# A change to a kernel

A Trainium2 kernel in raw Bass for eight cores. Each change is traced through the code before it is run; then its result is given, and at the end why.

## The inputs

From the reference program:

~~~python
D_MODEL = 1024
BATCH = 1
SEQ = 2048
DEPTH = 1
CHUNK = 64
CONV_WIDTH = 3
D_CONV = D_MODEL
CONV_GROUPS = 16
HEAD_DIM = 64
N_Q_HEADS = 16
N_KV_HEADS = 2
GQA_GROUP = N_Q_HEADS // N_KV_HEADS
D_ATTN = N_Q_HEADS * HEAD_DIM
D_KV = N_KV_HEADS * HEAD_DIM
WINDOW = 128
WINDOW_CHUNKS = WINDOW // CHUNK
RMS_EPS = 1e-6
NEG_INF = -1e30
SPLIT_SIZES = (D_CONV, D_CONV, D_CONV, D_CONV,
               D_ATTN, D_KV, D_KV, D_ATTN,
               D_MODEL, D_MODEL)
SPLIT_POINTS = tuple(int(v) for v in np.cumsum(SPLIT_SIZES)[:-1])
D_IN_PROJ = int(sum(SPLIT_SIZES))
kernel_name = "hybrid_shortconv_swa_sink_gated_merge"
_drawn_inputs = setup_inputs
def setup_inputs(seed: int = 0) -> dict:
    key = jax.random.key(seed)
    ks = jax.random.split(key, 10)
    x = jax.random.normal(ks[0], (BATCH, SEQ, D_MODEL), jnp.float32)
    norm_pre = 1.0 + 0.05 * jax.random.normal(ks[1], (DEPTH, D_MODEL), jnp.float32)
    w_in = jax.random.normal(ks[2], (DEPTH, D_MODEL, D_IN_PROJ), jnp.float32) * D_MODEL ** -0.5
    conv_w = jax.random.normal(ks[3], (DEPTH, CONV_WIDTH, D_CONV), jnp.float32) * CONV_WIDTH ** -0.5
    sinks = 0.5 * jax.random.normal(ks[4], (DEPTH, N_Q_HEADS), jnp.float32)
    w_proj_a = jax.random.normal(ks[5], (DEPTH, D_CONV, D_MODEL), jnp.float32) * D_CONV ** -0.5
    w_proj_b = jax.random.normal(ks[6], (DEPTH, D_ATTN, D_MODEL), jnp.float32) * D_ATTN ** -0.5
    w_out = jax.random.normal(ks[7], (DEPTH, D_MODEL, D_MODEL), jnp.float32) * D_MODEL ** -0.5
    norm_post = 1.0 + 0.05 * jax.random.normal(ks[8], (DEPTH, D_MODEL), jnp.float32)
    return {"x": x, "norm_pre": norm_pre, "w_in": w_in, "conv_w": conv_w, "sinks": sinks,
            "w_proj_a": w_proj_a, "w_proj_b": w_proj_b, "w_out": w_out, "norm_post": norm_post}
def setup_inputs(seed=0):
    import zlib
    import numpy as np
    out = dict(_drawn_inputs(seed))
    spreads = {}
    factors = {'sinks': 8.0}
    for name, (base, spread) in spreads.items():
        noise = np.random.default_rng([zlib.crc32(name.encode()), seed]).standard_normal(out[name].shape)
        drawn = base * np.exp(spread * noise) if base else spread * noise
        out[name] = __import__('jax').numpy.asarray(drawn.astype(out[name].dtype))
    for name, factor in factors.items():
        out[name] = (out[name] * factor).astype(out[name].dtype)
    return out
~~~

## The kernel

This version passes the check below. Parts that the changes do not touch are left out, as marked.

~~~python
from contextlib import ExitStack
import numpy as np
import concourse.bass as bass
from concourse import mybir
CORES = 8
P = 128
D = 1024
KT = D // P
SEQ = 2048
T = SEQ // CORES
NT = T // P
CHUNK = 64
NC = T // CHUNK
HALO = CHUNK
TH = HALO + T
HD = 64
NH = 16
GROUPS = 2
PAIRS = NH // 2
CW = 3
TC = T + CW - 1
SCALE = HD ** -0.5
EPS = 1e-6
NEG = -1e30
WIDE = 512
# ... lines 26 to 35 stand in the diff
    + [(kind, 0) for kind in ("q", "zb", "xa", "c", "za", "b")]
    + [(kind, 1) for kind in ("xa", "c", "za", "b", "q", "zb")]
    + [(kind, c) for c in range(NWIDE) for kind in ("ga", "pa")]
    + [(kind, c) for c in range(NWIDE) for kind in ("gb", "pb")]
)
TOKEN_MAJOR = ("ga", "pa", "gb", "pb")
JOBS, FIRST_JOB, PIECES = [], [], []
for chunk, (kind, at) in enumerate(CHUNKS):
# ... lines 44 to 51 stand in the diff
    else:
        JOBS += [(kind, at * 4 + n, first, n) for n in range(4)]
        PIECES += [chunk] * 4
FIRST_JOB.append(len(JOBS))
JOB = {(kind, tile): j for j, (kind, tile, _, _) in enumerate(JOBS)}
OUT_PIECE = len(PIECES)
# ... lines 58 to 77 stand in the diff
    ((2, 3, 4, 5, 6, 8, 9), (5, 6, 7, 8, 8, 10, 11), (8, 9, 10, 11, 11, 12, 13), (10, 11, 12, 13, 13, 14, 15))]
VALUE_STEPS = [tuple(PAIR_STEPS[s][-1] + n for n in (2, 4, 5)) for s in (1, 3)] + [
    (PAIR_STEPS[5][-1] + 1, PAIR_STEPS[5][-1] + 2, PAIR_STEPS[5][-1] + 3),
    (PAIR_STEPS[7][-1], PAIR_STEPS[7][-1] + 1, PAIR_STEPS[7][-1] + 2)]
SCORES_AFTER, MAX_AT, EXP_AT, SUM_AT, PROBS_AT, TURN_AFTER, TURNED_AT = (
# ... lines 83 to 102 stand in the diff
    ACT, ALU, AX = mybir.ActivationFunctionType, mybir.AluOpType, mybir.AxisListType
    def dram(name, shape, kind="ExternalInput"):
# ... lines 105 to 111 stand in the diff
    out = dram("out", [NT, P, D], kind="ExternalOutput")
    ctx = ExitStack()
    def sb(name, shape, dt=f32):
        return ctx.enter_context(nc.sbuf_tensor(name, shape, dt))
    def sem(name):
        return ctx.enter_context(nc.semaphore(name))
    w_raw = sb("w_raw", [P, RAW, PIECE])
    w_hi, w_lo = sb("w_hi", [P, RING, PIECE], f32r), sb("w_lo", [P, RING, PIECE], f32r)
    h_hi, h_lo = sb("h_hi", [P, KT, TH], f32r), sb("h_lo", [P, KT, TH], f32r)
    ua_hi, ua_lo = sb("ua_hi", [P, KT, T], f32r), sb("ua_lo", [P, KT, T], f32r)
    m_hi, m_lo = ua_hi, ua_lo
    ub_hi, ub_lo = sb("ub_hi", [P, KT, T], f32r), sb("ub_lo", [P, KT, T], f32r)
    queries = sb("queries", [P, 4, NC, P], f32r)
    keys = sb("keys", [P, GROUPS, 2, TH], f32r)
    v_hi, v_lo = sb("v_hi", [P, NC, P], f32r), sb("v_lo", [P, NC, P], f32r)
# ... lines 127 to 137 stand in the diff
    merged = stage[:, 0:NT * D].rearrange("p (t d) -> p t d", t=NT)
# ... lines 139 to 144 stand in the diff
    gpre = consts[:, 0:KT]
    taps = consts[:, KT:KT + CW * KT].rearrange("p (w k) -> p w k", w=CW)
# ... lines 147 to 171 stand in the diff
    bank_free = [sem(f"bank_free{n}") for n in range(8)]
    khi_ready, klo_ready, vT_done, vhi_ready, vlo_ready = map(
        sem, ("khi_ready", "klo_ready", "vT_done", "vhi_ready", "vlo_ready"))
    qhi_ready, tanh_ready, gate_ready = map(sem, ("qhi_ready", "tanh_ready", "gate_ready"))
    tap2_done, tap1_done, conv_done, gated_ready, tanh_normed = map(
        sem, ("tap2_done", "tap1_done", "conv_done", "gated_ready", "tanh_normed"))
    uahi_ready, ualo_ready = sem("uahi_ready"), sem("ualo_ready")
    scores_done, masked, max_ready, top_ready, negm_ready, exp_done = map(
        sem, ("scores_done", "masked", "max_ready", "top_ready", "negm_ready", "exp_done"))
    den_ready, rden_ready, probs_ready, pT_done, pthi_ready, ptlo_ready = map(
        sem, ("den_ready", "rden_ready", "probs_ready", "pT_done", "pthi_ready", "ptlo_ready"))
    values_done, attended, ubhi_ready, ublo_ready = map(sem, ("values_done", "attended", "ubhi_ready", "ublo_ready"))
    msum_ready, mT_done, mhi_ready, mlo_ready = map(sem, ("msum_ready", "mT_done", "mhi_ready", "mlo_ready"))
    rows_done, osq_done, oms_added, ors_ready, y_ready, res_added = map(
        sem, ("rows_done", "osq_done", "oms_added", "ors_ready", "y_ready", "res_added"))
    stored = sem("stored")
    def out_bank(t, begin, end):
        if (t, begin, end) == OUT_PARTS[-1]:
            return bank[:, SCORE_BANK, 0:end - begin]
        c = begin // WIDE
        return bank[:, OUT_BANK[t][c], begin - c * WIDE:end - c * WIDE]
    def f(ap):
        return ap.bitcast(f32)
    halves = (slice(0, PIECE // 2), slice(PIECE // 2, PIECE))
# ... lines 196 to 201 stand in the diff
    def frees(j):
        return bank_free[RELEASE[j][0]]
    def twice(ap):
        return ap.unsqueeze(1).to_broadcast([P, 2, ap.shape[1]])
    def piece_tile(ring, first, k, columns, wide=WIDE):
        per = PIECE // wide
        at = k % per * wide
        return ring[:, (first + k // per) % RING, at + columns.start:at + columns.stop]
    OUT_PARTS = [(0, 0, WIDE), (0, WIDE, D), (1, 0, WIDE), (1, WIDE, WIDE + WIDE // 2), (1, WIDE + WIDE // 2, D)]
    STORED_PARTS = [(t, begin, begin + WIDE) for t in range(NT) for begin in range(0, D, WIDE)]
    OUT_BANK = ((VALUE_BANK, VALUE_BANK + 1), (JOB_BANK[-4], JOB_BANK[-3]))
    values_bank = bank[:, VALUE_BANK:VALUE_BANK + 2, :].rearrange("p b (c g n) -> p (b c) g n", g=GROUPS, n=P)
    scores_bank = bank[:, SCORE_BANK, :].rearrange("p (c n) -> p c n", n=P)
    ctx.enter_context(nc.allow_non_contiguous_dma(reason="small constants, once"))
# ... lines 216 to 223 stand in the diff
                sp.dma_start(w_raw[:, p % RAW, :], pieces[p]).then_inc(raw_loaded[p % RAW], 16)
            for n, (begin, end) in enumerate(X_PARTS):
# ... lines 226 to 243 stand in the diff
                sp.dma_start(out[t][:, begin:end], x_rows[:, t, begin:end]).then_inc(stored, 16)
# ... lines 245 to 281 stand in the diff
                        pe.wait_ge(wlo_ready, first + k // 2 + 1)
                    mm = three(job_bank(j), [u[:, k, at + t * P:at + (t + 1) * P] for u in halves],
                               [piece_tile(w, first, k, slice(0, WIDE)) for w in (w_hi, w_lo)], k == 0, k == KT - 1)
                mm.then_inc(job_done, 1)
            def values_turned():
                pe.wait_ge(*drained(JOB["v", 0]))
                for c in range(NC):
                    mm = nc.tensor.transpose(bank[:, TURN_BANK, c * P:(c + 1) * P],
                                             v_turned[:, c * CHUNK:(c + 2) * CHUNK], ident[:, :])
                mm.then_inc(vT_done, 1)
            def scores(s):
# ... lines 293 to 298 left out
                for c in range(NC):
                    for part in range(2):
                        mm = nc.tensor.matmul(scores_bank[:, c, :], queries[:, s % 4, c, :],
# ... lines 302 to 304 left out
            def probs_turned(s):
# ... lines 306 to 310 left out
                for c in range(NC):
                    mm = nc.tensor.transpose(bank[:, TURN_BANK, c * P:(c + 1) * P], probs[:, s % 2, c, :], ident[:, :])
                mm.then_inc(pT_done, 1)
            def values(i):
                pe.wait_ge(ptlo_ready, 2 * i + 2)
# ... lines 316 to 323 stand in the diff
                mm.then_inc(values_done, 1)
            def merged_turned(c, t):
                n = c * NT + t
                pe.wait_ge(msum_ready, n + 1)
                if n >= 2:
                    pe.wait_ge(mlo_ready, n - 1)
                for k in range(4):
                    at = c * WIDE + k * P
# ... lines 332 to 337 stand in the diff
                    mm = nc.tensor.matmul(bank[:, SCORE_BANK, begin:end], x_rstd[:, n:n + 1].to_broadcast([P, P]),
                                          ident[:, 0:end - begin], start=True, stop=True)
                pe.wait_ge(twin_ready, 1)
                for n in range(2):
                    mm = nc.tensor.matmul(bank[:, SCORE_BANK, TH + n:TH + NC:2], twin[:, n, :], x_rstd[:, 0:NT],
                                          start=True, stop=True)
                mm.then_inc(rstd_spread, 1)
            pe.wait_ge(ident_ready, 1)
            for _ in range(WARM):
                nc.tensor.matmul(bank[:, TURN_BANK, 0:P], ident[:, :], ident[:, :], start=True, stop=True)
            for j, (kind, tile, first, n) in enumerate(JOBS):
# ... lines 349 to 359 stand in the diff
                    channel_job(j, slice(TH - TC, TH))
                elif kind in CHANNEL_MAJOR:
                    channel_job(j, slice(HALO, TH))
                elif kind in ("ga", "gb"):
                    token_job(j, first, n, (h_hi, h_lo), HALO)
                elif kind == "pa":
                    pe.wait_ge(ualo_ready, KT // 2)
# ... lines 367 to 382 left out
            def out_part(t, begin, end, half):
                c = begin // WIDE
                for k in range(half * 4, half * 4 + 4):
# ... lines 386 to 388 left out
                    at = k % 2 * WIDE - c * WIDE
                    cols = slice(at + begin, at + end)
                    mm = three(out_bank(t, begin, end), [m[:, k, t * P:(t + 1) * P] for m in (m_hi, m_lo)],
# ... lines 392 to 394 left out
            for j in (len(JOBS) - 4, len(JOBS) - 3):
                pe.wait_ge(*drained(j))
# ... lines 397 to 401 left out
            for t, begin, end in OUT_PARTS:
                if end - begin < WIDE:
                    out_part(t, begin, end, 0)
                out_part(t, begin, end, 1).then_inc(rows_done, 1)
# ... lines 406 to 420 stand in the diff
            def exponentials(s):
                act.wait_ge(negm_ready, s + 1)
                if s >= 2:
                    act.wait_ge(pT_done, s - 1)
                for c in range(NC):
                    A.activation(probs[:, s % 2, c, :], scores_bank[:, c, :], ACT.Exp, bias=negm[:, c:c + 1],
                                 scale=q_scale[:, c:c + 1], accum_out=esum[:, c:c + 1])
                A.activation(esink[:, :], negm[:, :], ACT.Exp, bias=sink[:, s:s + 1]).then_inc(exp_done, 1)
            def probabilities(s):
                act.wait_ge(rden_ready, s + 1)
                for c in range(NC):
                    i_ = A.activation(probs[:, s % 2, c, :], probs[:, s % 2, c, :], ACT.Copy, scale=rden[:, c:c + 1])
                i_.then_inc(probs_ready, 1)
            def probs_hi(s):
# ... lines 435 to 437 left out
                A.activation(pt_hi[:, s % 2, :, :].rearrange("p c n -> p (c n)"), bank[:, TURN_BANK, :],
                             ACT.Copy).then_inc(pthi_ready, 1)
            def ub_high(i):
                act.wait_ge(attended, i + 1)
                A.activation(ub_hi[:, 2 * i:2 * i + 2, :], gate_b[:, 2 * i:2 * i + 2, :], ACT.Copy,
                             scale=0.5).then_inc(ubhi_ready, 1)
            def merged_hi(c, t):
                n = c * NT + t
                act.wait_ge(mT_done, n + 1)
# ... lines 447 to 459 stand in the diff
                A.activation(half_rstd[:, :], x_rstd[:, :], ACT.Copy, scale=0.5)
                A.activation(rstd2[:, :], bank[:, SCORE_BANK, 0:TH], ACT.Square).then_inc(rstd2_ready, 1)
            def act_part(j, kind, tile):
                if DRAINED_WITH[j] != j:
                    return
                if kind == "k":
                    act.wait_ge(*drained(j))
                    for g in range(GROUPS):
                        for half in range(2):
                            i_ = A.activation(keys[half * HD:(half + 1) * HD, g, 0, :], k_normed[g * HD:(g + 1) * HD, :],
# ... lines 470 to 486 left out
                elif kind in ("ga", "gb"):
                    c, t = tile
                    act.wait_ge(job_done, j + 1)
                    if (kind, c) == ("ga", 0):
                        act.wait_ge(gated_ready, KT // 2)
                        act.wait_ge(gate_ready, KT)
                    else:
                        before, at = {("ga", 1): ("pa", 0), ("gb", 0): ("pa", 1), ("gb", 1): ("pb", 0)}[kind, c]
                        act.wait_ge(*drained(JOB[before, (at, t)]))
                    A.activation(tanh_wide[:, t, :], job_bank(j), ACT.Tanh, scale=half_rstd[:, t:t + 1]).then_inc(frees(j), 1)
                    if kind == "ga":
                        act.wait_ge(*drained(j))
# ... lines 499 to 516 stand in the diff
                    probs_hi(TURNED_AT[j])
                if j in UB_AT:
                    ub_high(UB_AT[j])
                if j == TURN_V_AFTER + 1:
                    act.wait_ge(vT_done, 1)
                    A.activation(v_hi[:, :, :].rearrange("p c n -> p (c n)"), bank[:, TURN_BANK, :],
                                 ACT.Copy).then_inc(vhi_ready, 1)
                before, at_before = JOBS[j - 1][0:2]
                if before == "c" and at_before % 2 == 1:
                    act.wait_ge(*drained(j - 1))
                    if at_before >= 4:
                        act.wait_ge(ualo_ready, (at_before - 4) // 2 + 1)
                    for i in (at_before - 1, at_before):
                        A.activation(conv[:, i % 4, :], cx[:, i % 4, CW - 1:], ACT.Copy,
                                     scale=taps[:, CW - 1, i:i + 1]).then_inc(tap2_done, 1)
# ... lines 532 to 555 left out
            for n, (t, begin, end) in enumerate(OUT_PARTS):
                act.wait_ge(rows_done, n + 1)
                A.activation(merged[:, t, begin:end], out_bank(t, begin, end), ACT.Square, scale=D ** -0.5,
                             accum_out=out_sq[:, n:n + 1]).then_inc(osq_done, 1)
# ... lines 560 to 574 stand in the diff
            def maxima(s, step):
                if step == 0:
                    dve.wait_ge(scores_done, s + 1)
                    V.tensor_scalar(scores_bank[:, 0, 0:CHUNK], scores_bank[:, 0, 0:CHUNK], halo_mask, None,
                                    ALU.add).then_inc(masked, 1)
                elif step == 1:
                    dve.wait_ge(masked, s + 1)
                    V.tensor_reduce(mx[:, :], scores_bank, AX.X, ALU.max).then_inc(max_ready, 1)
                elif step == 2:
                    dve.wait_ge(max_ready, s + 1)
                    V.tensor_tensor(top[:, :], mx[:, :], q_nscale[:, :], ALU.mult).then_inc(top_ready, 1)
# ... lines 586 to 599 left out
            def attend(i):
                dve.wait_ge(values_done, i + 1)
                dve.wait_ge(gate_ready, GATES.index(("zb", 2 * i + 1)) + 1)
                for g in range(GROUPS):
# ... lines 604 to 606 left out
                    i_ = V.tensor_tensor(gate, got, gate, ALU.mult)
# ... lines 608 to 612 left out
            def convolve(last):
# ... lines 614 to 617 left out
                for i in (last - 1, last):
                    dve.wait_ge(tap1_done, i + 1)
                    V.scalar_tensor_tensor(conv[:, i % 4, :], cx[:, i % 4, 0:T], taps[:, 0, i:i + 1], conv[:, i % 4, :],
                                           ALU.mult, ALU.add).then_inc(conv_done, 1)
            def ua_low(i):
                dve.wait_ge(uahi_ready, i // 2 + 1)
                V.scalar_tensor_tensor(ua_lo[:, i - 1:i + 1, :], conv[:, i % 4 - 1:i % 4 + 1, :], 0.5,
                                       f(ua_hi[:, i - 1:i + 1, :]), ALU.mult, ALU.subtract).then_inc(ualo_ready, 1)
            def merged_lo(c, t):
                n = c * NT + t
                dve.wait_ge(mhi_ready, n + 1)
                V.scalar_tensor_tensor(m_lo[:, c * 4:c * 4 + 4, t * P:(t + 1) * P],
                                       bank[:, SCORE_BANK + n % 2, :].rearrange("p (k n) -> p k n", n=P), 0.5,
                                       f(m_hi[:, c * 4:c * 4 + 4, t * P:(t + 1) * P]), ALU.mult,
# ... lines 632 to 638 stand in the diff
                n = JOBS[j][3]
                pair = slice(n - 1, n + 1)
                dve.wait_ge(job_done, j + 1)
                if kind == "v":
                    dve.wait_ge(rstd_ready, 1)
                    V.tensor_tensor(v_turned[:, :], job_bank(j)[:, 0:TH], rstd[:, :], ALU.mult).then_inc(frees(j), 1)
                elif kind == "k":
                    V.tensor_tensor(k_normed[:, :], job_bank(j)[:, 0:TH], rstd[:, :], ALU.mult).then_inc(frees(j), 1)
# ... lines 647 to 662 left out
                else:
                    c, t = tile
                    cols = slice(c * WIDE, (c + 1) * WIDE)
# ... lines 666 to 676 left out
            def second_part(j, kind, tile):
                if DRAINED_WITH[j] != j:
                    return
                if kind == "k":
                    dve.wait_ge(khi_ready, 1)
                    for g in range(GROUPS):
                        r = slice(g * HD, (g + 1) * HD)
                        for half in range(2):
                            i_ = V.tensor_tensor(keys[half * HD:(half + 1) * HD, g, 1, :], k_normed[r, :],
                                                 f(keys[r, g, 0, :]), ALU.subtract)
                    i_.then_inc(klo_ready, 1)
                elif kind == "q":
                    q = pair_banks(j, T).rearrange("p b (c n) -> p b c n", n=CHUNK)
                    for a in range(2):
                        r, cols = slice(a * HD, (a + 1) * HD), slice(a * CHUNK, (a + 1) * CHUNK)
                        pair = slice(tile % 4 - 1, tile % 4 + 1)
                        dve.wait_ge(qhi_ready, tile // 2 * 2 + a + 1)
                        i_ = V.tensor_tensor(queries[(1 - a) * HD:(2 - a) * HD, pair, :, cols], q[r],
# ... lines 695 to 702 left out
            def third_part(j, kind, tile):
# ... lines 704 to 708 left out
                V.tensor_tensor(conv[:, pair, :], conv[:, pair, :], gates[:, 2:4, :], ALU.mult).then_inc(gated_ready, 1)
            dve.wait_ge(consts_loaded, 16)
            V.tensor_scalar(nsink[:, :], sink, -1.0, None, ALU.mult).then_inc(nsink_ready, 1)
            dve.wait_ge(nsink_ready, 1)
            for k in range(KT):
# ... lines 714 to 721 stand in the diff
                if j in MAX_AT:
                    maxima(MAX_AT[j], 0)
                if j in SUM_AT:
                    sums(SUM_AT[j], 0)
                before = SPLIT_BESIDE.get(j - 1, [])
# ... lines 727 to 771 left out
            for n, (t, begin, end) in enumerate(OUT_PARTS):
                first = [part[0] for part in OUT_PARTS].index(t)
                last = n + 1 == len(OUT_PARTS) or OUT_PARTS[n + 1][0] != t
                dve.wait_ge(osq_done, n + 1)
                if n == first + 1:
                    V.tensor_scalar(out_ms[:, t:t + 1], out_sq[:, first:n], out_sq[:, n:n + 1], EPS, ALU.add,
                                    ALU.add).then_inc(oms_added, 1)
                elif n > first:
                    dve.wait_ge(oms_added, n - t - 1)
# ... lines 781 to 786 stand in the diff
                        if t_ == t:
                            V.scalar_tensor_tensor(x_rows[:, t, begin:end], y[:, t, begin:end], out_rstd[:, t:t + 1],
                                                   x_rows[:, t, begin:end], ALU.mult, ALU.add).then_inc(res_added, 1)
# ... lines 790 to 797 stand in the diff
                            pattern=[[-1, P]], channel_multiplier=1).then_inc(ident_ready, 1)
            pool.wait_ge(ident_ready, 1)
# ... lines 800 to 805 stand in the diff
                pool.wait_ge(oms_added, sum(part[0] <= t for part in OUT_PARTS) - t - 1)
                G.tensor_tensor(out_rstd[:, t:t + 1], out_ms[:, t:t + 1], mhalf[:, 0:1], ALU.pow).then_inc(ors_ready, 1)
    return nc
def lay_out(inputs):
    a = {name: np.asarray(value, dtype=np.float32) for name, value in inputs.items()}
# ... lines 811 to 819 left out
    def cut(w):
        per = PIECE // w.shape[1]
# ... lines 822 to 831 stand in the diff
    pieces = np.ascontiguousarray(np.stack(laid))
    def by_partition(vector):
        return vector.reshape(-1, P).T
    heads = a["sinks"][0].reshape(GROUPS, PAIRS // 2, 2).transpose(1, 0, 2).reshape(PAIRS, 2)
    vectors = [by_partition(a["norm_pre"][0])] + [by_partition(a["conv_w"][0, w]) for w in range(CW)]
    vectors.append(np.repeat(heads.T, CHUNK, axis=0))
    x = a["x"].reshape(SEQ, D)
    padded = np.concatenate([np.zeros((HALO, D), np.float32), x])
    maps = []
    for core in range(CORES):
        mask = np.full((P, 1), NEG if core == 0 else 0.0, np.float32)
# ... lines 843 to 849 stand in the diff
            "norm_post": np.ascontiguousarray(a["norm_post"]),
        })
# ... lines 852 to 858 left out
~~~

## The check

Each version is built for the chip and then run in the instruction-level simulator with its race detector on. The run must end, and the outputs must be finite and agree with the reference within bounds. A version can fail by a data race, a semaphore race, a deadlock, NaN or inf, wrong values, a read of memory that it has not written, or a refusal by the build. The simulator fills memory that was never written with NaN and refuses most reads of bytes that still belong to an earlier tile. The race detector takes semaphore waits and drains, with what follows from them, as order. Queue order serves between TensorE's matmuls and transposes, except in the row-tile case below; on another engine it does not order a compute instruction's write after an earlier compute instruction's read, whatever the distance. It also counts as data races, when nothing orders them, two engines on one PSUM bank and 32-partition quadrant, reads included; two matmuls from different row tiles of one tiling mode into one bank and quadrant; and two Pool instructions in which different Q7 cores both read or both write the same 16 partitions, the cores being counted from each operand's start partition. A wait on an engine's compute instruction covers its earlier compute instructions. Most reads of SBUF or PSUM bytes last written under another tensor's name are refused, padding included.

## Change 1, to the kernel above

~~~diff
--- before.py
+++ after.py
@@ -26,10 +26,10 @@
 NWIDE = D // WIDE
 PIECE = 1024
 RAW, RING = 5, 8
-HALVED = 3
+KV_COLS, KV_STEPS = 4 * GROUPS * HD, KT // 2
 X_PARTS = [(0, 1), (1, 2)] + [(k, k + 2) for k in range(2, KT, 2)]
-ROWS_BEFORE = 5
-WARM = 10
+ROWS_BEFORE = 24
+WARM = 8
 CHANNEL_MAJOR = ("q", "zb", "xa", "c", "za", "b")
 CHUNKS = (
     [("kv", 0)]
@@ -44,8 +44,7 @@
     first = len(PIECES)
     FIRST_JOB.append(len(JOBS))
     if kind == "kv":
-        JOBS += [("v", 0, first, 0), ("k", 0, first, 1)]
-        PIECES += [chunk] * 2
+        JOBS += [("v", 0, None, 0), ("k", 0, None, 1)]
     elif kind in TOKEN_MAJOR:
         JOBS += [(kind, (at, t), first, t) for t in range(NT)]
         PIECES += [chunk] * 4
@@ -58,20 +57,21 @@
 PIECES += [len(CHUNKS)] * 4 + [len(CHUNKS) + 1] * 4
 NPIECES = len(PIECES)
 BLOCKS = [(HALO + t * P, HALO + (t + 1) * P) for t in range(NT)] + [(0, HALO)]
+SUMMED = [(HALO + t * P, HALO + (t + 1) * P) for t in range(NT)] + [(0, P)]
 JOB_BANKS = 4
 SCORE_BANK, TURN_BANK, VALUE_BANK = 4, 5, 6
-EARLY_BANKS = (0, 1, 2, 3, VALUE_BANK, VALUE_BANK + 1)
-EARLY = len(EARLY_BANKS)
-JOB_BANK = [EARLY_BANKS[j] if j < EARLY else (j - EARLY) % JOB_BANKS for j in range(len(JOBS))]
+EARLY = 6
+EARLY_BANKS = (0, 1, 2, 2, 3, 3, VALUE_BANK, VALUE_BANK + 1)
+SHARED = range(2, EARLY)
+JOB_BANK = [EARLY_BANKS[j] if j < len(EARLY_BANKS) else (j - len(EARLY_BANKS)) % JOB_BANKS for j in range(len(JOBS))]
 DRAINED_WITH = [j + (kind in CHANNEL_MAJOR and n % 2 == 0) for j, (kind, _, _, n) in enumerate(JOBS)]
 RELEASE = [(JOB_BANK[last], sum(DRAINED_WITH[i] == i and JOB_BANK[i] == JOB_BANK[last] for i in range(last + 1)))
            for last in DRAINED_WITH]
-SIDE_BY_SIDE = {jobs[0]: jobs for jobs in (range(0, FIRST_JOB[1]), range(FIRST_JOB[1], EARLY), range(EARLY, EARLY + 2))}
+SIDE_BY_SIDE = {jobs[0]: jobs for jobs in (range(0, EARLY), range(EARLY, EARLY + 2))}
 NORM_JOB = 2
 DRAINED_BESIDE = {0: [], 1: [], NORM_JOB: [0, 1], NORM_JOB + 1: [2, 3]}
 DRAINED_BESIDE.update((j, [j]) for j in range(NORM_JOB + 2, len(JOBS)))
-SPLIT_BESIDE = {**DRAINED_BESIDE, NORM_JOB: [], NORM_JOB + 1: [3, 1], 5: [], 11: [11, 5]}
-NORM_AFTER = 5
+SPLIT_BESIDE = {**DRAINED_BESIDE, NORM_JOB: [], NORM_JOB + 1: [3, 1], 5: [], 7: [7, 5]}
 TURN_V_AFTER = EARLY
 PAIR_STEPS = [tuple(j + n for n in (0, 1, 2, 3, 4, 6, 7)) for j in (10, 19, 28, 35)] + [
     tuple(JOB["q", 4] + n for n in steps) for steps in
@@ -83,20 +83,24 @@
     {j: s for s, j in enumerate(step)} for step in zip(*PAIR_STEPS))
 VALUES_AFTER, ATTENDED_AT, UB_AT = ({j: i for i, j in enumerate(step)} for step in zip(*VALUE_STEPS))
 GATES = [(kind, tile) for kind, tile, _, n in JOBS if kind in ("za", "zb") and n % 2 == 1]
-FIRST_COUNTS = {1: (3, 1), 2: (1, 3, 0, 0)}
+FIRST_CHUNK = 2
+HI_FIRST = {0: (0, 2), 1: (2, 4)}
+LO_FIRST = {0: (0, 1), 1: (1, 4)}
 HI_COUNTS = {4: (1, 2, 1, 0), 2: (2, 2)}
 LO_COUNTS = {4: (0, 2, 1, 1), 2: (1, 3)}
-def splits(counts, ahead):
-    beside = {j: [] for j in range(-1, len(JOBS))}
-    for chunk in range(1, len(CHUNKS) + 1):
+def splits(counts, ahead, first):
+    beside = {j: [] for j in range(len(JOBS))}
+    for j, (begin, end) in first.items():
+        beside[j] += [p for p in range(NPIECES) if PIECES[p] == FIRST_CHUNK][begin:end]
+    for chunk in range(FIRST_CHUNK + 1, len(CHUNKS) + 1):
         pieces = [p for p in range(NPIECES) if PIECES[p] == chunk]
         jobs = range(FIRST_JOB[chunk - 1], FIRST_JOB[chunk])
-        for j, n in zip(jobs, FIRST_COUNTS.get(chunk, counts[len(jobs)])):
-            beside[j - ahead * (chunk in FIRST_COUNTS)] += pieces[:n]
+        for j, n in zip(jobs, counts[len(jobs)]):
+            beside[j - ahead] += pieces[:n]
             pieces = pieces[n:]
     return beside
-HI_BESIDE = splits(HI_COUNTS, 1)
-LO_BESIDE = splits(LO_COUNTS, 0)
+HI_BESIDE = splits(HI_COUNTS, 1, HI_FIRST)
+LO_BESIDE = splits(LO_COUNTS, 0, LO_FIRST)
 def build_program():
     nc = bass.Bass("TRN2", target_bir_lowering=False)
     f32, f32r = mybir.dt.float32, mybir.dt.float32r
@@ -105,7 +109,7 @@
         return nc.dram_tensor(name, shape, f32, kind=kind).ap()
     x_turned = dram("x_turned", [KT // 2, P, 2, TH])
     x_own = dram("x_own", [NT, P, D])
-    x_halo = dram("x_halo", [HALO, D])
+    kv_pieces = dram("kv_pieces", [KV_STEPS, P, KV_COLS])
     pieces = dram("pieces", [NPIECES, P, PIECE])
     small = dram("small", [P, KT + CW * KT + PAIRS + 1])
     norm_post = dram("norm_post", [1, D])
@@ -127,11 +131,12 @@
     probs = sb("probs", [P, 2, NC, P])
     pt_hi, pt_lo = sb("pt_hi", [P, GROUPS, NC, P], f32r), sb("pt_lo", [P, GROUPS, NC, P], f32r)
     gate_b = sb("gate_b", [P, KT, T])
+    kv_raw, kv_hi, kv_lo = (t[:, :, :].rearrange("p k n -> p (k n)").rearrange("p (s n) -> p s n", s=KV_STEPS)
+                            for t in (gate_b, ub_hi, ub_lo))
     y = gate_b[:, :, :].rearrange("p k n -> p (k n)").rearrange("p (t d) -> p t d", t=NT)
-    stage = sb("stage", [P, KT * TH + D])
+    stage = sb("stage", [P, max(8 * TC + 4 * T, NT * (D + WIDE))])
     xt = stage[:, 0:KT * TH].rearrange("p (k n) -> p k n", k=KT)
     v_turned, k_normed = stage[:, 0:TH], stage[:, TH:2 * TH]
-    halo_rows = stage[0:HALO, KT * TH:]
     xa_s = stage[:, 0:4 * TC].rearrange("p (k n) -> p k n", k=4)
     cx = stage[:, 4 * TC:8 * TC].rearrange("p (k n) -> p k n", k=4)
     conv = stage[:, 8 * TC:8 * TC + 4 * T].rearrange("p (k n) -> p k n", k=4)
@@ -139,6 +144,7 @@
     part_b = stage[:, NT * D:NT * (D + WIDE)].rearrange("p (t n) -> p t n", t=NT)
     gates = sb("gates", [P, 4, T])
     tanh_wide = gates[:, :, :].rearrange("p k n -> p (k n)").rearrange("p (t n) -> p t n", t=NT)
+    square, square_sum = (gates[:, :, :].rearrange("p k n -> p (k n)")[:, n * TH:(n + 1) * TH] for n in range(2))
     x_rows = sb("x_rows", [P, NT, D])
     gpost = sb("gpost", [P, D])
     consts = sb("consts", [P, KT + CW * KT + PAIRS + 1])
@@ -147,25 +153,27 @@
     sink = consts[:, KT + CW * KT:KT + CW * KT + PAIRS]
     halo_mask = consts[:, KT + CW * KT + PAIRS:]
     nsink = sb("nsink", [P, PAIRS])
-    mhalf = sb("mhalf", [P, len(BLOCKS)])
-    x_sq, x_ms, x_rstd, half_rstd = (sb(n, [P, len(BLOCKS)]) for n in ("x_sq", "x_ms", "x_rstd", "half_rstd"))
+    mhalf, shares = sb("mhalf", [P, len(BLOCKS)]), sb("shares", [P, 2])
+    x_ms, x_rstd, half_rstd = (sb(n, [P, len(BLOCKS)]) for n in ("x_ms", "x_rstd", "half_rstd"))
     rstd, rstd2 = sb("rstd", [P, TH]), sb("rstd2", [P, TH])
     q_scale, q_nscale, top = (sb(n, [P, NC]) for n in ("q_scale", "q_nscale", "top"))
-    ident = sb("ident", [P, P])
+    ident, primed = sb("ident", [P, P]), sb("primed", [P, len(BLOCKS)])
     twin = sb("twin", [P, 2, P])
     mx, negm, esum, esink, den, rden = (sb(n, [P, NC]) for n in ("mx", "negm", "esum", "esink", "den", "rden"))
     out_sq = sb("out_sq", [P, NT * NWIDE + 1])
     out_ms, out_rstd = sb("out_ms", [P, NT]), sb("out_rstd", [P, NT])
     bank = ctx.enter_context(nc.psum_tensor("bank", [P, 8, WIDE], f32))
     raw_loaded = [sem(f"raw_loaded{n}") for n in range(RAW)]
-    half_loaded = [sem(f"half_loaded{n}") for n in range(2 * HALVED)]
+    kv_loaded = [sem(f"kv_loaded{n}") for n in range(KV_STEPS)]
+    kvhi_ready, kvlo_ready = sem("kvhi_ready"), sem("kvlo_ready")
+    half_loaded = [sem(f"half_loaded{n}") for n in range(2)]
     half_hi_ready, half_lo_ready = sem("half_hi_ready"), sem("half_lo_ready")
     x_loaded = [sem(f"x_loaded{n}") for n in range(len(X_PARTS))]
-    rows_loaded = [sem(f"rows_loaded{n}") for n in range(len(BLOCKS))]
+    rows_loaded = [sem(f"rows_loaded{n}") for n in range(NT)]
     consts_loaded, gpost_loaded = map(sem, ("consts_loaded", "gpost_loaded"))
     pool_set, ident_ready, twin_ready, nsink_ready = map(sem, ("pool_set", "ident_ready", "twin_ready", "nsink_ready"))
-    xsq_done, xms_ready, xrs_ready, rstd_spread, rstd_ready, rstd2_ready = map(
-        sem, ("xsq_done", "xms_ready", "xrs_ready", "rstd_spread", "rstd_ready", "rstd2_ready"))
+    squared, summed, xsq_done, xms_ready, xrs_ready, rstd_spread, rstd_ready, rstd2_ready = map(
+        sem, ("squared", "summed", "xsq_done", "xms_ready", "xrs_ready", "rstd_spread", "rstd_ready", "rstd2_ready"))
     hhi_ready, hlo_ready = map(sem, ("hhi_ready", "hlo_ready"))
     whi_ready, wlo_ready = sem("whi_ready"), sem("wlo_ready")
     job_done = sem("job_done")
@@ -196,6 +204,8 @@
     def job_bank(j):
         return bank[:, JOB_BANK[j], :]
     def pair_banks(j, n):
+        if j in SHARED:
+            return bank[:, JOB_BANK[j], :].rearrange("p (b n) -> p b n", b=2)
         return bank[:, JOB_BANK[j] - 1:JOB_BANK[j] + 1, 0:n]
     def drained(j):
         return bank_free[RELEASE[j][0]], RELEASE[j][1]
@@ -216,8 +226,10 @@
     with ctx, nc.Block() as block:
         @block.sync
         def _(sp):
-            def load_half(p, h):
-                sp.dma_start(w_raw[:, p, halves[h]], pieces[p][:, halves[h]]).then_inc(half_loaded[2 * p + h], 16)
+            def load_half(h):
+                sp.dma_start(w_raw[:, 0, halves[h]], pieces[0][:, halves[h]]).then_inc(half_loaded[h], 16)
+            def load_kv(step):
+                sp.dma_start(kv_raw[:, step, :], kv_pieces[step]).then_inc(kv_loaded[step], 16)
             def load(p):
                 if p >= RAW:
                     sp.wait_ge(wlo_ready, p - RAW + 1)
@@ -226,18 +238,18 @@
                 tiles = slice(begin % 2, begin % 2 + end - begin)
                 sp.dma_start(xt[:, begin:end, :], x_turned[begin // 2][:, tiles, :]).then_inc(x_loaded[n], 16)
                 if begin % 2 == 0:
-                    load_half(begin // 4, begin // 2 % 2)
-            for p in range(2, HALVED):
-                load_half(p, 0)
-                load_half(p, 1)
-            for p in range(HALVED, ROWS_BEFORE):
+                    load_kv(begin // 2)
+                if begin < 2:
+                    load_half(begin)
+                else:
+                    load(begin // 2)
+            for p in range(KV_STEPS, ROWS_BEFORE):
                 load(p)
             for t in range(NT):
                 sp.dma_start(x_rows[:, t, :], x_own[t]).then_inc(rows_loaded[t], 16)
-            sp.dma_start(halo_rows, x_halo).then_inc(rows_loaded[NT], 16)
             for p in range(ROWS_BEFORE, NPIECES):
                 load(p)
-                if p == 2 * RING:
+                if p == ROWS_BEFORE:
                     sp.dma_start(gpost[:, :], norm_post.to_broadcast([P, D])).then_inc(gpost_loaded, 16)
             for n, (t, begin, end) in enumerate(STORED_PARTS):
                 sp.wait_ge(res_added, n + 1)
@@ -245,37 +257,81 @@
             sp.wait_ge(stored, 16 * len(STORED_PARTS))
         @block.tensor
         def _(pe):
-            def three(dst, stationary, moving, first, last):
+            def three(dst, stationary, moving, first, last, shared=False):
                 (s_hi, s_lo), (v_hi_, v_lo_) = stationary, moving
                 for n, (s, v) in enumerate(((s_hi, v_hi_), (s_hi, v_lo_), (s_lo, v_hi_))):
-                    mm = nc.tensor.matmul(dst, s, v, start=first and n == 0, stop=last and n == 2)
+                    mm = nc.tensor.matmul(dst, s, v, start=first and n == 0, stop=last and n == 2,
+                                          skip_group_check=shared)
                 return mm
-            def channel_tile(j, k, tokens, wide=WIDE):
+            def job_columns(j):
+                n = JOBS[j][3]
+                at = n % 2 * T if j in SHARED else 0
+                return job_bank(j)[:, at:at + T]
+            def channel_tile(j, k, tokens):
                 first, n = JOBS[j][2:]
-                per = PIECE // wide
-                p = first + k // per
-                if n == 0 and k % per == 0:
-                    pe.wait_ge(half_lo_ready if p < HALVED else wlo_ready, p + 1)
-                if n == 0 and p < HALVED and k % per == per // 2:
-                    pe.wait_ge(wlo_ready, p + 1)
-                if j == 0:
-                    pe.wait_ge(hlo_ready, k + 1)
+                if n == 0 and k % 2 == 0:
+                    pe.wait_ge(wlo_ready, first + k // 2 + 1)
                 cols = slice(n * P, (n + 1) * P)
-                return three(job_bank(j)[:, 0:tokens.stop - tokens.start],
-                             [piece_tile(w, first, k, cols, wide) for w in (w_hi, w_lo)],
+                return three(job_bank(j)[:, 0:tokens.stop - tokens.start], [piece_tile(w, first, k, cols) for w in (w_hi, w_lo)],
                              [h[:, k, tokens] for h in (h_hi, h_lo)], k == 0, k == KT - 1)
             def channel_job(j, tokens):
                 for k in range(KT):
                     mm = channel_tile(j, k, tokens)
                 mm.then_inc(job_done, 1)
-            def channel_jobs(jobs, tokens, wide=WIDE):
+            def channel_jobs(jobs, tokens):
                 for k in range(KT):
                     for j in jobs:
-                        mm = channel_tile(j, k, tokens, wide)
+                        mm = channel_tile(j, k, tokens)
                         if k == KT - 1:
                             mm.then_inc(job_done, 1)
-                    if NORM_JOB in jobs and k == NORM_AFTER:
-                        norm_spread()
+            def kv_tile(n, k):
+                at = k % 2 * 2 * GROUPS * HD + n * P
+                return [w[:, k // 2, at:at + P] for w in (kv_hi, kv_lo)], [h[:, k, :] for h in (h_hi, h_lo)]
+            def kv_first():
+                (v_w, v_h), (k_w, k_h) = kv_tile(0, 0), kv_tile(1, 0)
+                dst = [job_bank(j)[:, 0:TH] for j in range(2)]
+                pe.wait_ge(hhi_ready, 1)
+                pe.wait_ge(kvhi_ready, 1)
+                nc.tensor.matmul(dst[0], v_w[0], v_h[0], start=True, stop=False)
+                nc.tensor.matmul(dst[1], k_w[0], k_h[0], start=True, stop=False)
+                pe.wait_ge(hlo_ready, 1)
+                nc.tensor.matmul(dst[0], v_w[0], v_h[1], start=False, stop=False)
+                nc.tensor.matmul(dst[1], k_w[0], k_h[1], start=False, stop=False)
+                pe.wait_ge(kvlo_ready, 1)
+                nc.tensor.matmul(dst[0], v_w[1], v_h[0], start=False, stop=False)
+                nc.tensor.matmul(dst[1], k_w[1], k_h[0], start=False, stop=False)
+            def kv_step(k):
+                pe.wait_ge(hlo_ready, k + 1)
+                if k % 2 == 0:
+                    pe.wait_ge(kvlo_ready, k // 2 + 1)
+                for n in range(2):
+                    mm = three(job_bank(n)[:, 0:TH], *kv_tile(n, k), False, k == KT - 1)
+                    if k == KT - 1:
+                        mm.then_inc(job_done, 1)
+            def q_step(k):
+                if k == 0:
+                    pe.wait_ge(half_lo_ready, 1)
+                elif k == 1 or k % 2 == 0:
+                    pe.wait_ge(wlo_ready, k // 2 + 1)
+                for j in range(2, EARLY):
+                    first, n = JOBS[j][2:]
+                    cols = slice(n * P, (n + 1) * P)
+                    w_parts, h_parts = [piece_tile(w, first, k, cols) for w in (w_hi, w_lo)], [h[:, k, HALO:] for h in (h_hi, h_lo)]
+                    mm = three(job_columns(j), w_parts, h_parts, k == 0 and n % 2 == 0, k == KT - 1, shared=True)
+                    if k == KT - 1:
+                        mm.then_inc(job_done, 1)
+            def early_jobs():
+                kv_first()
+                q_step(0)
+                kv_step(1)
+                q_step(1)
+                for k in range(2, KT, 2):
+                    kv_step(k)
+                    kv_step(k + 1)
+                    if k == KT - 2:
+                        row_means()
+                    q_step(k)
+                    q_step(k + 1)
             def token_job(j, first, t, halves, at):
                 for k in range(KT):
                     if t == 0 and k % 2 == 0:
@@ -316,8 +372,7 @@
                 if i:
                     pe.wait_ge(attended, i)
                 else:
-                    for j in range(JOB_BANKS, EARLY):
-                        pe.wait_ge(*drained(j))
+                    pe.wait_ge(*drained(EARLY + 1))
                 for c in range(NC):
                     mm = three(values_bank[:, c, :, :], [v[:, c, :] for v in (v_hi, v_lo)],
                                [pt[:, :, c, :] for pt in (pt_hi, pt_lo)], True, True)
@@ -332,6 +387,12 @@
                     mm = nc.tensor.transpose(bank[:, SCORE_BANK + n % 2, k * P:(k + 1) * P],
                                              merged[:, t, at:at + P], ident[:, :])
                 mm.then_inc(mT_done, 1)
+            def row_means():
+                pe.wait_ge(summed, KT - 1)
+                for n, (begin, end) in enumerate(SUMMED):
+                    at = TH + NC + 2 * n
+                    mm = nc.tensor.matmul(bank[:, SCORE_BANK, at:at + 2], square_sum[:, begin:end], shares[:, :], start=True, stop=True)
+                mm.then_inc(xsq_done, 1)
             def norm_spread():
                 pe.wait_ge(xrs_ready, 1)
                 for n, (begin, end) in enumerate(BLOCKS):
@@ -349,11 +410,11 @@
                 for i in SIDE_BY_SIDE.get(j, [j]):
                     if JOB_BANK[i] in JOB_BANK[:i]:
                         pe.wait_ge(*drained(max(o for o in range(i) if JOB_BANK[o] == JOB_BANK[i])))
-                if j in SIDE_BY_SIDE:
-                    if kind == "v":
-                        channel_jobs(SIDE_BY_SIDE[j], slice(0, TH), 2 * P)
-                    else:
-                        channel_jobs(SIDE_BY_SIDE[j], slice(HALO, TH))
+                if j == 0:
+                    early_jobs()
+                    norm_spread()
+                elif j in SIDE_BY_SIDE:
+                    channel_jobs(SIDE_BY_SIDE[j], slice(HALO, TH))
                 elif j < EARLY + 2:
                     pass
                 elif kind in ("xa", "c"):
@@ -406,15 +467,14 @@
         @block.scalar
         def _(act):
             A = nc.scalar
-            def split_half_hi(p, h):
-                act.wait_ge(half_loaded[2 * p + h], 16)
-                A.activation(w_hi[:, p, halves[h]], w_raw[:, p, halves[h]], ACT.Copy).then_inc((half_hi_ready, whi_ready)[h], 1)
+            def split_half_hi(h):
+                act.wait_ge(half_loaded[h], 16)
+                A.activation(w_hi[:, 0, halves[h]], w_raw[:, 0, halves[h]], ACT.Copy).then_inc((half_hi_ready, whi_ready)[h], 1)
+            def split_kv_hi(step):
+                act.wait_ge(kv_loaded[step], 16)
+                A.activation(kv_hi[:, step, :], kv_raw[:, step, :], ACT.Copy).then_inc(kvhi_ready, 1)
             def split_hi(p):
-                if p < HALVED:
-                    split_half_hi(p, 0)
-                    split_half_hi(p, 1)
-                    return
-                act.wait_ge(raw_loaded[p % RAW], 16 * (p // RAW + (p % RAW >= HALVED)))
+                act.wait_ge(raw_loaded[p % RAW], 16 * (p // RAW + (p % RAW > 0)))
                 if p >= RING:
                     act.wait_ge(job_done, FIRST_JOB[PIECES[p - RING] + 1])
                 A.activation(w_hi[:, p % RING, :], w_raw[:, p % RAW, :], ACT.Copy).then_inc(whi_ready, 1)
@@ -447,13 +507,6 @@
                 A.activation(m_hi[:, c * 4:c * 4 + 4, t * P:(t + 1) * P],
                              bank[:, SCORE_BANK + n % 2, :].rearrange("p (k n) -> p k n", n=P), ACT.Copy,
                              scale=0.5).then_inc(mhi_ready, 1)
-            def x_norm():
-                for n, rows in enumerate([x_rows[:, t, :] for t in range(NT)] + [halo_rows]):
-                    act.wait_ge(rows_loaded[n], 16)
-                    squared = y[:, n, :] if n < NT else halo_rows
-                    i_ = A.activation(squared, rows, ACT.Square, scale=D ** -0.5,
-                                      accum_out=x_sq[0:rows.shape[0], n:n + 1])
-                i_.then_inc(xsq_done, 1)
             def norm_forms():
                 A.activation(q_scale[:, :], bank[:, SCORE_BANK, TH:TH + NC], ACT.Copy, scale=SCALE)
                 A.activation(q_nscale[:, :], bank[:, SCORE_BANK, TH:TH + NC], ACT.Copy, scale=-SCALE)
@@ -499,18 +552,20 @@
                         A.activation(tanh_wide[:, t, :], tanh_wide[:, t, :], ACT.Copy,
                                      scale=x_rstd[:, t:t + 1]).then_inc(tanh_normed, 1)
             act.dma_start(consts[:, :], small).then_inc(consts_loaded, 16)
+            act.wait_ge(pool_set, 1)
+            A.activation(primed[:, :], mhalf[:, :], ACT.Copy)
             act.wait_ge(consts_loaded, 16)
             for k in range(KT):
                 act.wait_ge(x_loaded[max(n for n, (begin, _) in enumerate(X_PARTS) if begin <= k)], 16)
                 A.activation(h_hi[:, k, :], xt[:, k, :], ACT.Copy, scale=gpre[:, k:k + 1]).then_inc(hhi_ready, 1)
-                if k % 2 == 0:
-                    split_half_hi(k // 4, k // 2 % 2)
-            for p in HI_BESIDE[-1]:
-                split_hi(p)
-            act.wait_ge(pool_set, 3)
+                if k == 0:
+                    split_kv_hi(0)
+                if k < 2:
+                    split_half_hi(k)
+                elif k % 2 == 1:
+                    split_kv_hi(k // 2)
+                    split_hi(k // 2)
             for j, (kind, tile, first, n) in enumerate(JOBS):
-                if j == NORM_JOB - 2:
-                    x_norm()
                 if j in EXP_AT:
                     exponentials(EXP_AT[j])
                 if j in TURNED_AT:
@@ -560,15 +615,14 @@
         @block.vector
         def _(dve):
             V = nc.vector
-            def split_half_lo(p, h):
-                dve.wait_ge((half_hi_ready, whi_ready)[h], p + 1)
-                V.tensor_tensor(w_lo[:, p, halves[h]], w_raw[:, p, halves[h]], f(w_hi[:, p, halves[h]]),
+            def split_half_lo(h):
+                dve.wait_ge((half_hi_ready, whi_ready)[h], 1)
+                V.tensor_tensor(w_lo[:, 0, halves[h]], w_raw[:, 0, halves[h]], f(w_hi[:, 0, halves[h]]),
                                 ALU.subtract).then_inc((half_lo_ready, wlo_ready)[h], 1)
+            def split_kv_lo(step):
+                dve.wait_ge(kvhi_ready, step + 1)
+                V.tensor_tensor(kv_lo[:, step, :], kv_raw[:, step, :], f(kv_hi[:, step, :]), ALU.subtract).then_inc(kvlo_ready, 1)
             def split_lo(p):
-                if p < HALVED:
-                    split_half_lo(p, 0)
-                    split_half_lo(p, 1)
-                    return
                 dve.wait_ge(whi_ready, p + 1)
                 V.tensor_tensor(w_lo[:, p % RING, :], w_raw[:, p % RAW, :], f(w_hi[:, p % RING, :]),
                                 ALU.subtract).then_inc(wlo_ready, 1)
@@ -632,7 +686,8 @@
                                        ALU.subtract).then_inc(mlo_ready, 1)
             def x_mean():
                 dve.wait_ge(xsq_done, 1)
-                V.tensor_scalar(x_ms[:, :], x_sq[:, :], EPS, None, ALU.add).then_inc(xms_ready, 1)
+                means = bank[:, SCORE_BANK, TH + NC:TH + NC + 2 * len(SUMMED):2]
+                V.tensor_scalar(x_ms[:, :], means, EPS, None, ALU.add).then_inc(xms_ready, 1)
             def first_part(j, kind, tile):
                 if kind in ("q", "ga", "gb") or DRAINED_WITH[j] != j:
                     return
@@ -714,8 +769,13 @@
                 dve.wait_ge(hhi_ready, k + 1)
                 V.scalar_tensor_tensor(h_lo[:, k, :], xt[:, k, :], gpre[:, k:k + 1], f(h_hi[:, k, :]), ALU.mult,
                                        ALU.subtract).then_inc(hlo_ready, 1)
-                if k % 2 == 0:
-                    split_half_lo(k // 4, k // 2 % 2)
+                if k == 0:
+                    split_kv_lo(0)
+                if k < 2:
+                    split_half_lo(k)
+                elif k % 2 == 1:
+                    split_kv_lo(k // 2)
+                    split_lo(k // 2)
             for j, (kind, tile, first, n) in enumerate(JOBS):
                 if j == NORM_JOB - 1:
                     x_mean()
@@ -781,6 +841,7 @@
                     V.tensor_tensor(out_ms[:, t:t + 1], out_ms[:, t:t + 1], out_sq[:, n:n + 1], ALU.add).then_inc(oms_added, 1)
                 V.tensor_tensor(y[:, t, begin:end], out_bank(t, begin, end), gpost[:, begin:end], ALU.mult).then_inc(y_ready, 1)
                 if last:
+                    dve.wait_ge(rows_loaded[t], 16)
                     dve.wait_ge(ors_ready, t + 1)
                     dve.wait_ge(y_ready, n + 1)
                     for t_, begin, end in STORED_PARTS:
@@ -790,8 +851,8 @@
         @block.gpsimd
         def _(pool):
             G = nc.gpsimd
-            G.memset(x_sq[:, :], 0.0).then_inc(pool_set, 1)
             G.memset(mhalf[:, :], -0.5).then_inc(pool_set, 1)
+            G.memset(shares[:, :], 1.0 / D).then_inc(pool_set, 1)
             G.memset(ident[:, :], 0.0).then_inc(pool_set, 1)
             pool.wait_ge(pool_set, 3)
             G.affine_select(out=ident[:, :], in_=ident[:, :], compare_op=ALU.not_equal, fill=1.0, base=0,
@@ -800,6 +861,16 @@
             G.tensor_copy(twin[:, :, :].rearrange("p r (a n) -> p r a n", a=2),
                           ident[:, :].rearrange("p (r n) -> p r n", r=2).unsqueeze(2).to_broadcast([P, 2, 2, CHUNK])
                           ).then_inc(twin_ready, 1)
+            for k in range(KT):
+                pool.wait_ge(x_loaded[max(n for n, (begin, _) in enumerate(X_PARTS) if begin <= k)], 16)
+                if k == 0:
+                    G.tensor_tensor(square_sum, xt[:, 0, :], xt[:, 0, :], ALU.mult).then_inc(squared, 1)
+                    continue
+                if k > 1:
+                    pool.wait_ge(summed, k - 1)
+                G.tensor_tensor(square, xt[:, k, :], xt[:, k, :], ALU.mult).then_inc(squared, 1)
+                pool.wait_ge(squared, k + 1)
+                G.tensor_tensor(square_sum, square_sum, square, ALU.add).then_inc(summed, 1)
             pool.wait_ge(xms_ready, 1)
             G.tensor_tensor(x_rstd[:, :], x_ms[:, :], mhalf[:, :], ALU.pow).then_inc(xrs_ready, 1)
             for t in range(NT):
@@ -822,10 +893,10 @@
         return list(w.reshape(-1, per, P, w.shape[1]).transpose(0, 2, 1, 3).reshape(-1, P, PIECE))
     laid = []
     for kind, at in CHUNKS:
-        if kind == "kv":
-            laid += cut(np.concatenate([v, k], axis=1))
-        else:
+        if kind != "kv":
             laid += cut(by_kind[kind][:, at * WIDE:(at + 1) * WIDE])
+    vk = np.concatenate([v, k], axis=1)
+    kv_pieces = np.ascontiguousarray(vk.reshape(KV_STEPS, 2, P, 2 * GROUPS * HD).transpose(0, 2, 1, 3).reshape(KV_STEPS, P, KV_COLS))
     for half in range(2):
         for at in range(NWIDE):
             laid += cut(by_kind["out"][half * WIDE:(half + 1) * WIDE, at * WIDE:(at + 1) * WIDE])
@@ -843,7 +914,7 @@
         own = padded[core * T:core * T + TH].T.reshape(KT // 2, 2, P, TH).transpose(0, 2, 1, 3)
         maps.append({
             "x_turned": np.ascontiguousarray(own),
-            "x_halo": np.ascontiguousarray(padded[core * T:core * T + HALO]),
+            "kv_pieces": kv_pieces,
             "x_own": np.ascontiguousarray(x[core * T:(core + 1) * T].reshape(NT, P, D)),
             "pieces": pieces,
             "small": np.ascontiguousarray(np.concatenate(vectors + [mask], axis=1)),
~~~

### Trace

1. Hunks, in order.
- Constants: `HALVED` goes. `KV_COLS = 512`, `KV_STEPS = 4`, `ROWS_BEFORE = 24`, `WARM = 8`.
- Jobs: `v` and `k` take no piece, so `q` starts at piece 0.
- Banks: `EARLY_BANKS = (0, 1, 2, 2, 3, 3, 6, 7)` and `SHARED = range(2, 6)`. `SIDE_BY_SIDE` becomes `{0: range(0, 6), 6: range(6, 8)}`. `SPLIT_BESIDE` moves job 5 to step 7.
- Splits: `HI_FIRST`, `LO_FIRST`, `FIRST_CHUNK`.
- DRAM: `kv_pieces` replaces `x_halo`.
- SBUF: `kv_raw`, `kv_hi`, `kv_lo` are views of `gate_b`, `ub_hi`, `ub_lo`. `stage` shrinks. `square` and `square_sum` lie in `gates`. `shares` and `primed` are new.
- Semaphores: `kv_loaded`, `kvhi_ready`, `kvlo_ready`, `squared`, `summed`. `half_loaded` has 2 entries and `rows_loaded` has 2.
- `pair_banks`: one bank for shared jobs.
- SP: load order, and `gpost` at piece 24.
- PE: `kv_first`, `kv_step`, `q_step`, `early_jobs`, `row_means`, and a new branch at j == 0.
- ACT and DVE: startup splits, `x_norm` removed, `x_mean` reads PSUM, a wait on `rows_loaded` at the tail.
- Pool: sums of squares. `lay_out`: the kv pieces.

2. Sizes of the views. Four steps of 512 columns make 2048, which equals KT*T = 8*256, so the three kv views fit. `stage` has max(8*258 + 1024, 2*1536) = 3088 columns. `xt` takes 8*320 = 2560, `conv` ends at 3088 and `part_b` at 3072. `square_sum` ends at column 640 of 1024. All fit.

3. Do the load counts agree with the waits? SP issues kv steps 0 to 3, halves 0 and 1, and pieces 1, 2, 3. Then `load(4)` goes to slot 4, and `load(5)` waits for `wlo_ready` >= 1. `split_hi(p)` waits for 16*(p//5 + (p%5 > 0)): p=1 gives 16, p=4 gives 16, p=5 gives 16 (slot 0's first whole load), p=6 gives 32. These match.

4. Pool chain. At k=0 `square_sum` is written and `squared` is 1. At k=1 `square` is written, and `squared` >= 2 precedes the add that makes `summed` 1. At k=2 `pool.wait_ge(summed, k - 1)` holds back the overwrite of `square`. At k=7 `summed` ends at 7, which is `row_means`' `KT - 1`. Every operand starts at partition 0, so each Q7 core keeps its own partitions. The reads of `xt` come before `v_turned` through summed, xsq_done, xms_ready, xrs_ready and the spread.

5. `row_means` writes columns 324 to 329 of bank 4, inside 512. `shares` is set before `ident_ready`, which PE has waited for. The means operand is a single PSUM input to a DVE instruction, which is legal. `norm_spread` writes bank 4 only after `xrs_ready`, hence after the DVE read.

6. Written bits in shared bank 2. Job 2 at k=0 starts with `start=True`, which clears the bits of the whole bank in the four quadrants. Job 3 at k=0 has `start=False` on columns 256 to 511, finds clear bits and overwrites, then accumulates. The Trainium skill's page "PSUM — Partial Sum Buffer" gives exactly this idiom: `first_mm` only on the first matmul issued in the bank, with disjoint columns. The sums would be right.

7. Bank and release tables, run by hand. JOBS: 0 = v, 1 = k, 2 to 5 = q with n = 0 to 3, 6 to 9 = zb. JOB_BANK = 0, 1, 2, 2, 3, 3, 6, 7, 0, 1, 2, 3, ... DRAINED_WITH[2] = 3, [3] = 3, [4] = 5, [5] = 5. RELEASE[2] is JOB_BANK[3] = 2 with the count over i <= 3 of i == 3, so (2, 1). RELEASE[4] is (3, 1).

8. Is the PE loop's bank guard still right when two jobs of one side-by-side group share a bank? The lines, first in the loop body, are:
`for i in SIDE_BY_SIDE.get(j, [j]):`
`if JOB_BANK[i] in JOB_BANK[:i]:`
`pe.wait_ge(*drained(max(o for o in range(i) if JOB_BANK[o] == JOB_BANK[i])))`
At j = 0 the range is 0 to 5.
- i=0: the prefix is empty, no wait.
- i=1: bank 1 in [0], no.
- i=2: bank 2 in [0, 1], no.
- i=3: bank 2 in [0, 1, 2], yes. o = 2, and `drained(2)` is (bank_free[2], 1). PE waits for `bank_free2` >= 1.
- i=5: bank 3 in [0, 1, 2, 2, 3], yes. It would wait for `bank_free3` >= 1.
Both waits stand before `if j == 0: early_jobs()`.

9. Can anything raise `bank_free2` before that? Semaphores start at nothing, and the increments come through `frees(j)` at a drain. The first drain into bank 2 is of jobs 2 and 3, and for jobs 0 to 5 `job_done` is raised only in `kv_step` and `q_step`, inside `early_jobs`, behind the wait. The q drain's final lines are left out, but the printed `second_part` for q waits for `qhi_ready` on DVE. DVE at j = 1 calls `x_mean`, which waits for `xsq_done`; only `row_means`, also inside `early_jobs`, raises that. DVE therefore never reaches the drain. PE waits on DVE, DVE waits on PE.

10. Was the guard harmless before the change? The old banks for jobs 0 to 5 were all distinct (0, 1, 2, 3, 6, 7), and group {6, 7} had banks 0 and 1, whose earlier owners lay outside the group. Shared banks inside a group are what turns the guard on itself. No printed line exempts `SHARED` there.

11. Remaining places. `pool_set` >= 1 on ACT is met by the memset of `mhalf`, first on its queue. `values` waits for drained(7) = (bank_free[7], 1), which is consistent. `x_rows` has its wait before the residual. In `kv_pieces`, (4, 2, P, 256) transposed matches `kv_tile`'s offset k%2*256 + n*128. Nothing here fails sooner, and nothing looks like a build refusal.

12. Weighing. The self-wait of step 8 is certain on every schedule and is met after the warm-up matmuls, before any real matmul. Other engines run a few startup instructions with orders closed above, then stall: DVE in `x_mean`, Pool on `xms_ready`, SP on `wlo_ready`. The forecast is a deadlock, with PE stuck on `bank_free2`.

Verdict before the run: it deadlocks (chance of passing: 3 in 100).

### Result

The version deadlocked.

~~~text
DeadlockException: Deadlock detected!
simulate(): machine quiescent with 5 timeline(s) still parked — deadlock:
  Core 0: PE waits for ACT, ACT waits for PE.
  Core 0: PE is stuck at I-250 (EventSemaphore, just after kernel.py:408): bank_free2 (Sem143) is 0 and must be >= 1. ACT I-2783 (Activation, kernel.py:549) would add 1, but comes 303 instructions after I-2480, where ACT is stuck; 4 more instructions would add to it.
  Core 0: ACT is stuck at I-2480 (EventSemaphore, just before kernel.py:597): rstd_spread (Sem133) is 0 and must be >= 1. PE I-425 (Matmult, kernel.py:403) would add 1, but comes 175 instructions after I-250, where PE is stuck.
  Core 0: DVE is stuck at I-3009 (EventSemaphore, just before kernel.py:690): xsq_done (Sem130) is 0 and must be >= 1. PE I-393 (Matmult, kernel.py:394) would add 1, but comes 143 instructions after I-250, where PE is stuck.
  Core 0: PL is stuck at I-3580 (EventSemaphore, just before kernel.py:875): xms_ready (Sem131) is 0 and must be >= 1. DVE I-3010 (TensorScalarPtr, kernel.py:690) would add 1, but comes 1 instruction after I-3009, where DVE is stuck.
  Core 0: SP is stuck at I-71 (EventSemaphore, just before kernel.py:236): wlo_ready (Sem139) is 5 and must be >= 6. DVE I-3012 (TensorTensor, kernel.py:627) would add 1, but comes 3 instructions after I-3009, where DVE is stuck; 82 more instructions would add to it.
~~~

## Trying a fix

Step 8 found it: PE's parked wait, `bank_free2` 0 against 1, is its i=3 wait at j = 0. ACT, DVE and Pool park behind it on `rstd_spread`, `xsq_done` and `xms_ready`; SP waits at `wlo_ready` 5 of 6. Jobs below `EARLY` need no guard.

~~~diff
--- before.py
+++ after.py
@@ -409,5 +409,5 @@
             for j, (kind, tile, first, n) in enumerate(JOBS):
                 for i in SIDE_BY_SIDE.get(j, [j]):
-                    if JOB_BANK[i] in JOB_BANK[:i]:
+                    if i >= EARLY and JOB_BANK[i] in JOB_BANK[:i]:
                         pe.wait_ge(*drained(max(o for o in range(i) if JOB_BANK[o] == JOB_BANK[i])))
                 if j == 0:
~~~

Jobs 0 to 5 are the first users of their banks, so no drain is lost. Exempting them also removes the waits at j = 3 and j = 5; the latter would likely block job 7, since `SPLIT_BESIDE` puts job 5's drain after it. Jobs 10 and 11 still wait for banks 2 and 3. The risk is a second fault in the never-run code: shared-bank sums, views or left-out drain lines. The printed counts agree. Chance of passing: 82 in 100.

The patched version passed the check.

The run confirms that the guard on the first group was the fault and that nothing behind it fails the check; the patched version was not run on a chip. The patch cures it and gives up no part of the change: jobs 0 to 5 have no owner from an earlier group to wait for, and later jobs keep their guards. No other printed place needs mending. The startup hunks passed together; none was tested alone. Whether the wait at j = 5 would have blocked by itself was not tried either, and that likelihood rests in part on left-out lines of the DVE loop that use `SPLIT_BESIDE`.

## Why change 1 failed

The rule comes from the code: a queue cannot wait for a count that depends on its own later instructions. Before the change, distinct banks for jobs 0 to 5 kept the guard idle there. Inside bank 2 or 3 the jobs need no drain between them: disjoint columns, one `start=True`. A chip would hang as well: the Trainium skill's "Debugging Trainium Hangs" lists unsatisfiable semaphore waits as a cause (not run).

The trace in hindsight. The forecast was right. Step 8 decided it by running the guard at j = 0 through i = 3, ahead of `early_jobs()`. Step 9 closed the cycle through DVE's `x_mean`, and the message shows DVE parked there as stated. The pair that the message names is PE and ACT, with ACT on `rstd_spread`; the trace does not mention that stall. Step 9 notes that the final lines of the q drain are left out; its conclusion does not need them. Steps 8, 9 and 10 hold. The pass of the patched version bears out steps 2 to 6 and 11 as far as the simulator goes: view sizes, load counts, the Pool chain, the written bits and the layout of `kv_pieces`.

To carry over. When a change lets jobs of one jointly issued group share a PSUM bank, run the loop that waits for the bank's earlier owner over every member of the group. Check that the waiting queue issues neither such an owner, nor anything that the owner's drain depends on, after the wait.
